# A change to a kernel

A Trainium2 kernel in raw Bass. Each change is traced through the code before it is run; then its result is given, and at the end why.

## The inputs

From the reference program:

~~~python
D_MODEL = 1024
BATCH = 1
SEQ = 128
DEPTH = 2
DEC_BATCH = 1
DEC_SEQ = 256
PAST_LEN = 128
GRID_W = 64
N_EVEN = (DEPTH + 1) // 2
N_ODD = DEPTH // 2
H_A = 4
DK_A = D_MODEL // 16
DV_A = D_MODEL // 8
GK_RANK = 16
GATE_TEMP = 16.0
H_B = 4
DK_B = D_MODEL // 16
DV_B = D_MODEL // 8
CHUNK = 64
REC_SIZES = (H_A * DK_A, H_A * DK_A, H_A * DV_A, H_A * DV_A, H_B * DK_B, H_B * DK_B, H_B * DV_B, H_B * DV_B, 2 * GK_RANK, 4 * H_B)
REC_IN = sum(REC_SIZES)
REC_OUT = H_A * DV_A + H_B * DV_B
HY_ORDER = 2
HY_EMB = 33
HY_BANDS = (HY_EMB - 1) // 2
HY_FFN = 64
HY_TARGET = 1e-2
HY_FAST_PCT = 0.3
HY_SLOW_PCT = 1.5
HY_MAX_DECAY = abs(math.log(HY_TARGET)) / HY_FAST_PCT
HY_MIN_DECAY = abs(math.log(HY_TARGET)) / HY_SLOW_PCT
N_GROUPS = 4
EXP_PER_GROUP = 4
N_EXPERTS = N_GROUPS * EXP_PER_GROUP
TOP_K = 2
D_EXPERT = D_MODEL // 2
N_MOD = 6
POS_THETA = 10000.0
EPS = 1e-6
kernel_name = 'hybrid_prefix_diffusion_gla_mlstm_hyena_hmoe'
~~~

The reference program's inputs, by name, type and shape:

~~~text
x_prompt: float32 [1, 128, 1024]
x_sample: float32 [1, 256, 1024]
state_gla: float32 [1, 1, 2, 4, 64, 128]
state_mlstm_c: float32 [1, 1, 2, 4, 64, 128]
state_mlstm_n: float32 [1, 1, 2, 4, 64]
state_mlstm_m: float32 [1, 1, 2, 4]
c: float32 [1, 1024]
c_ctx: float32 [1024]
norm1_w: float32 [2, 1024]
norm2_w: float32 [2, 1024]
norm_f_w: float32 [1024]
ada_w: float32 [2, 1024, 6144]
ada_b: float32 [2, 6144]
rec_w_in: float32 [1, 1024, 3120]
gla_gk_w: float32 [1, 2, 16, 256]
gla_gk_b: float32 [1, 2, 256]
mlstm_gate_b: float32 [1, 2, 2, 4]
gla_norm_w: float32 [1, 128]
mlstm_norm_w: float32 [1, 128]
rec_w_out: float32 [1, 1024, 1024]
hy_w_in: float32 [1, 1024, 3072]
hy_conv_w: float32 [1, 3, 3072]
hy_f_w1: float32 [1, 33, 64]
hy_f_b1: float32 [1, 64]
hy_f_freq1: float32 [1, 64]
hy_f_w2: float32 [1, 64, 64]
hy_f_b2: float32 [1, 64]
hy_f_freq2: float32 [1, 64]
hy_f_w3: float32 [1, 64, 4096]
hy_f_bias: float32 [1, 2, 1024]
hy_w_out: float32 [1, 1024, 1024]
moe_w_group: float32 [2, 1024, 4]
moe_b_group: float32 [2, 4]
moe_w_router: float32 [2, 1024, 16]
moe_b_router: float32 [2, 16]
moe_w_gate: float32 [2, 16, 1024, 512]
moe_w_up: float32 [2, 16, 1024, 512]
moe_w_down: float32 [2, 16, 512, 1024]
~~~

## The kernel

This version passes the check below. Parts that the changes do not touch are left out, as marked.

~~~python
import math
from contextlib import ExitStack
import numpy as np
import concourse.bass as bass
from concourse import mybir
F32 = mybir.dt.float32
U32 = mybir.dt.uint32
I32 = mybir.dt.int32
ALU = mybir.AluOpType
ACT = mybir.ActivationFunctionType
AX = mybir.AxisListType
P = 128
# ... lines 13 to 15 left out
T = LP + LS
# ... lines 17 to 46 left out
def tables():
# ... lines 48 to 85 left out
    return dict(t_common=common, t_rec=rec, t_hy=hy, t_emb=np.ascontiguousarray(emb), t_decay=dec, t_pos=pos)
def build(nc, A, O):
    ctx = ExitStack()
    with ctx:
# ... lines 90 to 92 left out
        def S(name):
            if name not in semaphores:
                semaphores[name] = ctx.enter_context(nc.semaphore(name))
            return semaphores[name]
# ... lines 97 to 125 left out
                self.at, self.high = 0, 0
            def get(self, n, high=False, parts=P):
                if high:
                    a, self.high = self.high, self.high + n
                    assert self.high <= 2 * SLOT, self.high
                    return ring[0:parts, 4:6, :].rearrange("p a b -> p (a b)")[:, a:a + n]
                a, self.at = self.at, self.at + n
                assert self.at <= WORK, self.at
                return work[0:parts, a:a + n]
        bank_uses = [0] * 8
        jobs = {}
        turn = [0]
        def claim(key, bank=None, keep=()):
            if bank is None:
                while turn[0] % 8 in keep:
                    turn[0] += 1
                bank = turn[0] % 8
                turn[0] += 1
            bank_uses[bank] += 1
            jobs[key] = (bank, bank_uses[bank])
            return bank
        bank_full = [S(f"bank{b}_full") for b in range(8)]
        bank_free = [S(f"bank{b}_free") for b in range(8)]
        def bank(key):
            return ps[jobs[key][0]]
        def opened(eng, key):
            b, use = jobs[key]
            if use > 1:
                eng.wait_ge(bank_free[b], use - 1)
        def full(eng, key):
            b, use = jobs[key]
            eng.wait_ge(bank_full[b], use)
        def done(ins, key):
            ins.then_inc(bank_full[jobs[key][0]], 1)
        def free(ins, key):
            ins.then_inc(bank_free[jobs[key][0]], 1)
        claim("vec", 7)
        ADA_BANK = 6
        def claim_ada(l, pair):
            claim(("adam", l, pair), ADA_BANK)
            claim(("adac", l, pair), ADA_BANK)
        for j in range(NT):
            for hf in range(2):
                claim(("x", j, hf), (2 * j + hf) % 5)
        MODS = ["rec", "moe0", "hy", "moe1"]
        UMODS = ["rec", "hy"]
        claim(("ss", "rec"), 5)
        for l in range(2):
            for pair in range(3):
                claim_ada(l, pair)
# ... lines 176 to 185 stand in the diff
            for j in range(NT):
                claim((n, j), keep=held)
        for k in range(4):
            claim(("keT", k), keep=held)
        for d in range(2):
            for j in range(NT):
                claim(("A", d, j), keep=held)
        for d in range(2):
            claim(("kv", d, 0), keep=held)
        for d in range(2):
            claim(("kv", d, 1), keep=held)
        for j in range(NT):
            claim(("oa", j), keep=held)
        claim("mtok", keep=held)
        held = (ADA_BANK, 7)
        claim("qk0", 7)
        claim("kbt", keep=held)
        for h in range(H):
            claim(("qk", h), keep=held)
            for d in range(2):
                claim(("nM", d, h), keep=held)
        for d in range(2):
            claim(("C", d))
        for j in range(NT):
            for d in range(2):
                for hp in range(2):
                    claim(("num", j, d, hp))
        claim("shw", 7)
        for j in range(NT):
            for hf in range(2):
                claim(("mixT", j, hf), 2 * j + hf)
        claim(("rt", 0), 7)
        claim(("rs", 0), 6)
        for m in range(DC):
            claim(("ro", m), m % 6)
            if m == 2:
                claim("f1", 5)
            if m == 5:
                claim("f2", 1)
        KEEP_AT = list(range(8, 14))
        def claim_moe(l):
            claim(("rtt", l), 1)
            for j in range(NT):
                for hf in range(2):
                    claim(("xt", l, j, hf), (2, 3, 4, 5, 6, 0)[2 * j + hf])
            claim(("pos", l), 7)
            for p in range(NE):
                for h in range(2):
                    claim((l, p, "X", h), 6 + h)
                if l == 1 and p - 1 in KEEP_AT:
# ... lines 236 to 299 left out
        REC_ORDER = [(0, ("qka", 3)), (3, ("qkb", 3)), (1, ("va", 2)), (4, ("vb", 2)), (2, ("ra", 2)), (5, ("ob", 2))]
# ... lines 301 to 354 left out
        qkb = a.get(4 * T).rearrange("p (m t) -> p m t", m=4)
# ... lines 356 to 358 left out
        trec = a.get(10 * P)
        mneg = [trec[:, 0:512], trec[:, 512:1024]]
        amask = [trec[:, 1024:1152].bitcast(U32), trec[:, 1152:1280].bitcast(U32)]
        wg = trec.rearrange("p (k n) -> p k n", k=DC)
# ... lines 363 to 559 left out
                    load(item)
                    for n in range(4):
                        sp.dma_start(ring[64:65, 0, n * D:(n + 1) * D], A["hy_f_bias"][0, n // 2:n // 2 + 1, :]).then_inc(S("w3_row_loaded"), 16)
                store(NE - 2)
                store(NE - 1)
                overflow_sp(l)
                for j in range(NT):
                    sp.wait_ge(S(f"token_rows_{j}"), 32 * (l + 1))
            def overflow_sp(l):
                sp.wait_ge(S("overflow_flag"), l + 1)
                over = sp.value_load(flag[0:1, 0:1], min_val=0, max_val=T + CAP - CAP2)
                with sp.If(over > CAP):
                    sp.nop().then_inc(S(f"over{l}_y_stored"), 16)
                    sp.wait_ge(S(f"over{l}_x_ready"), 1)
                    for c in range(OVF):
                        with sp.Fori(0, NE) as e:
                            n = e + NE * c
                            sp.wait_ge(S(f"over{l}_y_stored"), 16 * n + 16)
                            sp.dma_start(ug[:, 0, :], x_dram[ROWS:, :].rearrange("(e s) d -> e s d", s=P)[e + c * NE]).then_inc(S(f"over{l}_rows"), 16)
                            for kind in range(3):
                                k = 8 if kind < 2 else 4
                                sp.dma_start(ring[:, 1 + kind, :].rearrange("p (k n) -> p k n", k=k),
                                             moe_src(l, kind, e)).then_inc(S(f"over{l}_loaded"), 16)
                            sp.wait_ge(S(f"over{l}_y"), n + 1)
                            sp.dma_start(y_dram[ROWS:, :].rearrange("(e s) d -> e s d", s=P)[e + c * NE],
                                         yov).then_inc(S(f"over{l}_y_stored"), 16)
                    sp.wait_ge(S(f"over{l}_y_stored"), 16 * NE * OVF + 16)
                with sp.Else():
                    sp.nop()
                sp.nop()
            sp.dma_start(x_in[:, 0, :], A["x_prompt"][0]).then_inc(S("x_loaded"), 16)
            sp.dma_start(x_in[:, 1:3, :], A["x_sample"][0].rearrange("(j p) d -> p j d", p=P)).then_inc(S("x_loaded"), 16)
            sp.dma_start(pos_in, A["t_pos"].rearrange("(j p) d -> p j d", p=P)).then_inc(S("x_loaded"), 16)
            for item in order:
                if item[0] == "load":
                    load(item)
                else:
                    moe_loads(item[1])
            for j in range(NT):
                sp.wait_ge(S("out_rows"), j + 1)
                dst = O[0][0] if j == 0 else O[1][0, (j - 1) * P:j * P, :]
                sp.dma_start(dst, x_out[:, j, :]).then_inc(S("y_out_stored"), 16)
            sp.wait_ge(S("y_out_stored"), 16 * NT)
        @block.gpsimd
        def _(pool):
            def clear(ap, name):
                pool.memset(ap, 0.0).then_inc(S(name), 1)
            clear(wg, "wg_cleared")
            clear(zeros[:], "zeros_cleared")
            clear(gkw, "gkw_cleared")
# ... lines 610 to 616 stand in the diff
            pool.dma_start(wg[:, :, 0:32], w_in[:, :, base - 32:base]).then_inc(S("wg_loaded"), 16)
            for q in range(4):
                typ, d = q // 2, q % 2
                pool.dma_start(wg[:, :, 32 + 32 * q:36 + 32 * q],
                               w_in[:, :, base + 8 * d + 4 * typ:base + 8 * d + 4 * typ + 4]).then_inc(S("wg_loaded"), 16)
            pool.wait_ge(S("gkw_cleared"), 1)
            for d in range(2):
                pool.dma_start(gkw[16 * d:16 * d + 16, 256 * d:256 * d + 256], A["gla_gk_w"][0, d]).then_inc(S("rec_small_loaded"), 16)
            pool.wait_ge(S("mcol_cleared"), 1)
            for d in range(2):
                for typ in range(2):
                    pool.dma_start(mcol[32 * d:32 * d + 4, typ:typ + 1],
                                   A["mlstm_gate_b"][0, d, typ].rearrange("(h o) -> h o", o=1)).then_inc(S("rec_small_loaded"), 16)
                pool.dma_start(mcol[32 * d:32 * d + 4, 2:3],
                               A["state_mlstm_m"][0, 0, d].rearrange("(h o) -> h o", o=1)).then_inc(S("rec_small_loaded"), 16)
            pool.dma_start(m0b, A["state_mlstm_m"][0, 0].rearrange("d h -> (d h)").partition_broadcast(P)).then_inc(S("rec_small_loaded"), 16)
            pool.dma_start(gnw[:, 0:DV], A["gla_norm_w"][0].partition_broadcast(P)).then_inc(S("rec_small_loaded"), 16)
            pool.dma_start(gnw[:, DV:], A["mlstm_norm_w"][0].partition_broadcast(P)).then_inc(S("rec_small_loaded"), 16)
            for d in range(2):
                for kc in range(2):
                    pool.dma_start(S0[:, d, kc, :], A["state_gla"][0, 0, d, 2 * kc:2 * kc + 2].rearrange("h k v -> (h k) v")).then_inc(S("rec_small_loaded"), 16)
                    pool.dma_start(C0[:, d, kc, 0:DV], A["state_mlstm_c"][0, 0, d, 2 * kc:2 * kc + 2].rearrange("h k v -> (h k) v")).then_inc(S("rec_small_loaded"), 16)
                    pool.dma_start(C0[:, d, kc, DV:], A["state_mlstm_n"][0, 0, d, 2 * kc:2 * kc + 2].rearrange("h (k o) -> (h k) o", o=1)).then_inc(S("rec_small_loaded"), 16)
            for l in range(2):
                pool.dma_start(wr[:, :, l, 0:NG], A["moe_w_group"][l].rearrange("(k p) n -> p k n", p=P)).then_inc(S("router_loaded"), 16)
                pool.dma_start(wr[:, :, l, NG:], A["moe_w_router"][l].rearrange("(k p) n -> p k n", p=P)).then_inc(S("router_loaded"), 16)
                pool.dma_start(b20[:, l, 0:NG], A["moe_b_group"][l].partition_broadcast(P)).then_inc(S("router_loaded"), 16)
# ... lines 644 to 650 stand in the diff
                pool.dma_start(x_dram[a0:a0 + p_ * n, :].rearrange("(p a) (h n) -> p (a h) n", p=p_, n=512),
                               bc(zeros[0:p_].unsqueeze(1), [p_, 2 * n, 512])).then_inc(S("x_rows_cleared"), 16)
            pool.wait_ge(S("gla_exp"), 2)
            evacuated(pool, ("qka", 3))
            for d in range(2):
                pool.tensor_tensor(ek[:, 2 * d:2 * d + 2, :], ek[:, 2 * d:2 * d + 2, :], qka[:, 2:4, :],
                                   ALU.mult).then_inc(S("ke"), 1)
            for d in range(2):
                evacuated(pool, ("kv", d, 0))
                for kc in range(2):
                    pool.dma_start(O[2][0, 0, d, 2 * kc:2 * kc + 2].rearrange("h k v -> (h k) v"), S1[:, d, kc, :]).then_inc(S("states_stored"), 16)
            pool.wait_ge(S("qin_exp"), 8)
            evacuated(pool, ("qkb", 1))
            for d in range(2):
                pool.tensor_tensor(qin[:, d, :, :], qin[:, d, :, :], qkb[:, 0:2, P:T], ALU.mult).then_inc(S("qin"), 1)
            for d in range(2):
                evacuated(pool, ("C", d))
                for kc in range(2):
                    pool.dma_start(O[3][0, 0, d, 2 * kc:2 * kc + 2].rearrange("h k v -> (h k) v"), Cout[:, d, kc * 129:kc * 129 + DV]).then_inc(S("states_stored"), 16)
                    pool.dma_start(O[4][0, 0, d, 2 * kc:2 * kc + 2].rearrange("h (k o) -> (h k) o", o=1), Cout[:, d, kc * 129 + DV:kc * 129 + DV + 1]).then_inc(S("states_stored"), 16)
                at = (LP - 1, 0)[d]
                pool.wait_ge(S("m_rows"), 1)
                pool.dma_start(O[5][0, 0, d].rearrange("(h o) -> h o", o=1), g36[32 * d:32 * d + 4, 2, at:at + 1]).then_inc(S("states_stored"), 16)
            pool.wait_ge(S("states_stored"), 16 * 14)
            full(pool, ("mixT", NT - 1, 1))
            for dst, src in (
                (embT, A["t_emb"]), (hw1, A["hy_f_w1"][0]), (hw2, A["hy_f_w2"][0]),
                (fprm[:, 0:1], A["hy_f_b1"].rearrange("o (n c) -> (o n) c", c=1)),
                (fprm[:, 1:2], A["hy_f_freq1"].rearrange("o (n c) -> (o n) c", c=1)),
                (fprm[:, 2:3], A["hy_f_b2"].rearrange("o (n c) -> (o n) c", c=1)),
                (fprm[:, 3:4], A["hy_f_freq2"].rearrange("o (n c) -> (o n) c", c=1)),
            ):
                pool.dma_start(dst, src).then_inc(S("hy_small_loaded"), 16)
            pool.dma_start(thy, A["t_hy"]).then_inc(S("dft_loaded"), 16)
            pool.dma_start(dcy, A["t_decay"].rearrange("(j p) n -> p j n", p=P)).then_inc(S("decay_loaded"), 16)
            pool.memset(h2T[64:65, :], 0.0).then_inc(S("h2_row"), 1)
            pool.wait_ge(S("h2_row"), 1)
            for a0, _ in SEQS:
                pool.memset(h2T[64:65, a0:a0 + 1], 1.0).then_inc(S("h2_row"), 1)
            def shift_rows(l):
                pool.wait_ge(S("mod_rows_stored"), 32 * (l + 1))
                pool.wait_ge(S("h2_row"), 3)
                pool.dma_start(shift_in[:, 0:2, :].rearrange("p v d -> p (v d)"),
                               shift_dram[l].rearrange("v d -> (v d)").partition_broadcast(P)).then_inc(S("mod_rows_loaded"), 16)
                pool.dma_start(shift_in[:, 2, :], A["ada_b"][l, 3 * D:4 * D].partition_broadcast(P)).then_inc(S("mod_rows_loaded"), 16)
                pool.wait_ge(S("mod_rows_loaded"), 32 * (l + 1))
                for v in range(2):
                    pool.tensor_tensor(shift_bc[:, v, :].rearrange("p (k m r) -> p m r k", k=DC, m=DC),
                                       shift_in[:, v, :].rearrange("p (m r k) -> p m r k", m=DC, k=DC),
                                       shift_in[:, 2, :].rearrange("p (m r k) -> p m r k", m=DC, k=DC), ALU.add).then_inc(S("mod_rows_ready"), 1)
# ... lines 701 to 771 left out
        def _(act):
# ... lines 773 to 779 left out
                (vrows[0:8, 0, :], A["c_ctx"].rearrange("(a b) -> a b", b=P)),
                (vrows[8:16, 0, :], A["c"].rearrange("o (a b) -> (o a) b", b=P)),
                (vrows[16:32, 0, :], A["norm1_w"].rearrange("l (a b) -> (l a) b", b=P)),
                (vrows[32:48, 0, :], A["norm2_w"].rearrange("l (a b) -> (l a) b", b=P)),
                (vrows[48:56, 0, :], A["norm_f_w"].rearrange("(a b) -> a b", b=P)),
                (vrows[56:60, 0, :], A["gla_gk_b"].rearrange("o d (a b) -> (o d a) b", b=P)),
                (vrows[0:96, 1, :], A["ada_b"].rearrange("l (a b) -> (l a) b", b=P)),
                (vrows[0:72, 2, :], A["hy_conv_w"].rearrange("o t (a b) -> (o t a) b", b=P)),
            ):
                act.dma_start(dst, src).then_inc(S("vec_rows_loaded"), 16)
            act.preload_act_table(ACT.Silu)
            def ada_rows(l, pair):
                full(act, ("adam", l, pair))
                if l or pair:
                    full(act, ("adac", l - (pair == 0), (pair - 1) % 3))
                if pair == 2 or l and pair == 0:
                    act.wait_ge(S("mod_rows_stored"), 32 * (l + (pair == 2)))
                free(act.copy(adar, bank(("adam", l, pair))[:]), ("adam", l, pair))
                if pair == 1:
                    evacuated(act, ("adam", l, pair))
                    for hf in range(2):
                        act.dma_start(shift_dram[l, :, hf * 512:(hf + 1) * 512], adar[64 + 32 * hf:66 + 32 * hf, :]).then_inc(S("mod_rows_stored"), 16)
                if l == 1 and pair == 2:
                    evacuated(act, ("adam", l, pair))
                    for hf in range(2):
                        act.dma_start(gate_dram[:, hf * 512:(hf + 1) * 512], adar[64 + 32 * hf:66 + 32 * hf, :]).then_inc(S("mod_rows_stored"), 16)
            for j in range(NT):
                full(act, ("x", j, 0))
                free(act.copy(xT[:, 0:4, j * P:(j + 1) * P], bank(("x", j, 0))[:].rearrange("p (n t) -> p n t", n=4)), ("x", j, 0))
            def square_part(name, m):
                x_ready(act, name, m)
                act.activation(squares[name][:, m, :], xT[:, m, :], ACT.Square).then_inc(S("squares"), 1)
            def square(name):
                for m in range(DC):
                    square_part(name, m)
            def root(name):
                full(act, ("ss", name))
                act.wait_ge(S("eps_set"), 1)
                free(act.activation(rstd[:], bank(("ss", name))[:, 0:T], ACT.Sqrt, bias=eps[:, 0:1], scale=1.0 / D), ("ss", name))
            def modulate(name):
                root(name)
                for m in range(DC):
                    add_shift(act, name, m)
            evacuated(act, "vec")
            act.wait_ge(S("silc_cleared"), 1)
            act.activation(silc[:, :, 0:2].rearrange("p k v -> p v k"), vecT[:, 0:2 * DC].rearrange("p (v k) -> p v k", v=2),
                           ACT.Silu).then_inc(S("silu_c"), 1)
            square("rec")
            root("rec")
            ada_rows(0, 0)
# ... lines 830 to 839 stand in the diff
                act.activation(gt[:, m, :], bank(("glog", m))[:, 0:T], ACT.Abs, bias=col(V_GKB + m)).then_inc(S("glog_abs"), 1)
            act.wait_ge(S("mlstm_f"), 1)
            act.wait_ge(S("rec_small_loaded"), 16 * REC_SMALL)
            act.activation(g36[:, 2, :], g36[:, 1, :], ACT.Abs, bias=mcol[0:36, 1:2]).then_inc(S("f_abs"), 1)
            act.wait_ge(S("glog_abs"), 4)
            chain(act.activation(gt, gt, ACT.Exp, scale=-1.0))
            act.activation(gt, gt, ACT.Ln, bias=ones[:, 0:1]).then_inc(S("gla_ln"), 1)
            act.wait_ge(S("f_abs"), 1)
            chain(act.activation(g36[:, 2, :], g36[:, 2, :], ACT.Exp, scale=-1.0))
            act.activation(g36[:, 2, :], g36[:, 2, :], ACT.Ln, bias=ones[0:36, 0:1]).then_inc(S("mlstm_ln"), 1)
            act.wait_ge(S("gla_diff"), 1)
            act.activation(eq, gt, ACT.Exp, scale=1.0 / 16).then_inc(S("gla_exp"), 1)
            act.activation(ek, gt, ACT.Exp, scale=-1.0 / 16).then_inc(S("gla_exp"), 1)
            act.activation(fexp, fcol, ACT.Exp, scale=1.0 / 16).then_inc(S("gla_fexp"), 1)
            ada_rows(1, 0)
            for j in range(NT):
                full(act, ("ra", j))
                free(act.activation(mix_tok[:, j, 0:512], bank(("ra", j))[:], ACT.Silu), ("ra", j))
            ada_rows(1, 1)
            for j in range(NT):
                full(act, ("ob", j))
                free(act.activation(mix_tok[:, j, 512:], bank(("ob", j))[:], ACT.Sigmoid), ("ob", j))
            for k in range(4):
                full(act, ("keT", k))
                free(act.copy(ke_s[:, 2 * k:2 * k + 2, :], bank(("keT", k))[:, 0:2 * P].rearrange("p (a n) -> p a n", a=2)), ("keT", k))
            act.wait_ge(S("gla_fexp"), 1)
            for d in range(2):
                full(act, ("kv", d, 0))
                for kc in range(2):
                    ins = act.activation(S1[:, d, kc, :], bank(("kv", d, 0))[:, kc * DV:(kc + 1) * DV], ACT.Copy,
                                         scale=fexp[:, 2 * d + kc, 2:3])
                free(ins, ("kv", d, 0))
            ada_rows(1, 2)
            for j in range(NT):
                full(act, ("oa", j))
                act.activation(osq[:, j, :], bank(("oa", j))[:], ACT.Square).then_inc(S("gla_squares"), 1)
            full(act, "mtok")
            act.copy(atok, bank("mtok")[:, 0:108].rearrange("p (j c) -> p j c", j=NT)).then_inc(S("atok"), 1)
            free(act.activation(emt, bank("mtok")[:, 108:216].rearrange("p (j c) -> p j c", j=NT), ACT.Exp), "mtok")
            for j in range(NT):
                full(act, ("oa", j))
            full(act, "kbt")
            free(act.copy(kbt, bank("kbt")[:, 0:2 * P].rearrange("p (a n) -> p a n", a=2)), "kbt")
            for h in range(H):
                kc, r0 = h // 2, (h % 2) * DK
                for d in range(2):
                    c = 4 * d + h
                    full(act, ("nM", d, h))
                    act.activation(qin[r0:r0 + DK, d, kc, :], bank(("nM", d, h))[r0:r0 + DK, P:T], ACT.Exp,
                                   bias=m0b[r0:r0 + DK, c:c + 1]).then_inc(S("qin_exp"), 1)
# ... lines 890 to 1020 left out
        def _(v):
# ... lines 1022 to 1030 left out
            v.tensor_tensor(x_in[:, 1:3, :], x_in[:, 1:3, :], pos_in, ALU.add).then_inc(S("x_pos"), 1)
            for j in range(NT):
                full(v, ("x", j, 1))
                free(v.tensor_copy(xT[:, 4:8, j * P:(j + 1) * P], bank(("x", j, 1))[:].rearrange("p (n t) -> p n t", n=4)), ("x", j, 1))
            full(v, "vec")
            free(v.tensor_copy(vecT[:], bank("vec")[:, 0:V_ALL]), "vec")
            def ada_cols(l, pair):
                key = ("adac", l, pair)
                at = V_ADA + l * NMOD * DC + 2 * DC * pair
                full(v, key)
                rows = bank(key)[:].rearrange("p (m q r) -> p m q r", m=4, q=4)[:, :, :, 0:2]
                bias = vecT[:, at:at + 2 * DC].rearrange("p (q m) -> p m q", m=4).unsqueeze(3)
                out = ada[:, l, 2 * DC * pair:2 * DC * (pair + 1), :].rearrange("p (q m) v -> p m q v", m=4)
                free(v.tensor_tensor(out, rows, bc(bias, [P, 4, 4, 2]), ALU.add), key)
            def gains(name):
                l, part = MODV[name]
                evacuated(v, ("adac", l, (part + 1) // 2))
                if name != "rec":
                    v.wait_ge(S("xn"), UMODS.index(name) * DC)
                    v.wait_ge(S("u_chunks"), DC)
                v.scalar_tensor_tensor(mA[:], ada[:, l, (part + 1) * DC:(part + 2) * DC, :], 1.0,
                                       bc(vecT[:, NVEC[name]:NVEC[name] + DC].unsqueeze(2), [P, DC, 2]),
                                       ALU.add, ALU.mult).then_inc(S("mA_ready"), 1)
                v.wait_ge(S("mA_ready"), UMODS.index(name) + 1)
            def modulate(name):
                s = squares[name]
                gains(name)
                evacuated(v, ("ss", name))
                chain(v.reciprocal(rstd[:], rstd[:]))
                for m in range(DC):
                    for q, (a0, a1) in enumerate(SEQS):
                        ins = v.scalar_tensor_tensor(s[:, m, a0:a1], xT[:, m, a0:a1], mA[:, m, q:q + 1], rstd[:, a0:a1],
                                                     ALU.mult, ALU.mult)
                    ins.then_inc(S("xn"), 1)
            def residual(key, m, l, part):
                full(v, key)
                for q, (a0, a1) in enumerate(SEQS):
                    ins = v.scalar_tensor_tensor(xT[:, m, a0:a1], bank(key)[:, a0:a1], mod(l, part, m, q),
                                                 xT[:, m, a0:a1], ALU.mult, ALU.add)
                free(ins, key)
            evacuated(v, ("ss", "rec"))
            chain(v.reciprocal(rstd[:], rstd[:]))
            for m in range(DC):
                v.tensor_tensor(sq[:, m, :], xT[:, m, :], rstd[:], ALU.mult).then_inc(S("xn"), 1)
            ada_cols(0, 0)
            gains("rec")
            v.wait_ge(S("xn"), DC)
            for m in range(DC):
                for q, (a0, a1) in enumerate(SEQS):
                    ins = v.tensor_scalar(uT[:, m, a0:a1], sq[:, m, a0:a1], mA[:, m, q:q + 1], mod(0, 0, m, q), ALU.mult, ALU.add)
                ins.then_inc(S("u_chunks"), 1)
# ... lines 1082 to 1087 stand in the diff
            full(v, "mg")
            v.wait_ge(S("g36_cleared"), 1)
            v.tensor_copy(g36[:, 0, :], bank("mg")[0:36, 0:T])
            v.tensor_copy(g36[:, 1, :], bank("mg")[64:100, 0:T]).then_inc(S("mlstm_f"), 1)
            v.wait_ge(S("mlstm_f"), 1)
# ... lines 1093 to 1101 stand in the diff
                full(v, ("glog", m))
                v.wait_ge(S("glog_abs"), m + 1)
                free(v.tensor_scalar(B_[:, m, :], bank(("glog", m))[:, 0:T], col(V_GKB + m), 0.0, ALU.add, ALU.min), ("glog", m))
            ada_cols(0, 2)
            v.wait_ge(S("gla_ln"), 1)
            evacuated(v, ("glog", 3))
            chain(v.tensor_tensor(B_, B_, gt, ALU.subtract))
            for m in range(4):
                for a0, a1 in SEQS:
                    src, dst = B_[:, m, a0:a1], gt[:, m, a0:a1]
                    if m >= 2:
                        src, dst = src[:, ::-1], dst[:, ::-1]
                    ins = v.tensor_tensor_scan(dst, bc(ones[:, 0:1], [P, a1 - a0]), src, 0.0, ALU.mult, ALU.add)
            chain(ins)
            v.tensor_copy(refs[:, 0:2, :], gt[:, 0:2, 63::P])
            chain(v.tensor_copy(refs[:, 2:4, :], gt[:, 2:4, 64::P]))
            for d, (first, second, end) in enumerate(((1, 2, LP - 1), (2, 1, 0))):
                r = refs[:, 2 * d:2 * d + 2, :]
                fc = fcol[:, 2 * d:2 * d + 2, :]
                v.tensor_copy(fc[:, :, 0:1], r[:, :, first:first + 1])
                v.tensor_tensor(fc[:, :, 1:2], r[:, :, second:second + 1], r[:, :, first:first + 1], ALU.subtract)
                ins = v.tensor_tensor(fc[:, :, 2:3], gt[:, 2 * d:2 * d + 2, end:end + 1], r[:, :, 0:1], ALU.subtract)
            chain(ins)
            v.tensor_tensor(gt.rearrange("p m (j t) -> p (m j) t", j=NT), gt.rearrange("p m (j t) -> p (m j) t", j=NT),
                            bc(refs.rearrange("p m j -> p (m j)").unsqueeze(2), [P, 4 * NT, P]),
                            ALU.subtract).then_inc(S("gla_diff"), 1)
            for j in range(NT):
                full(v, ("va", j))
                free(v.tensor_copy(va[:, j, :], bank(("va", j))[:]), ("va", j))
            for j in range(NT):
                full(v, ("vb", j))
                free(v.tensor_copy(vb[:, j, :, 0:DV], bank(("vb", j))[:].rearrange("p (h n) -> p h n", h=H)), ("vb", j))
            ada_cols(1, 0)
            v.wait_ge(S("mlstm_ln"), 1)
            chain(v.tensor_scalar(g36[:, 1, :], g36[:, 1, :], mcol[0:36, 1:2], 0.0, ALU.add, ALU.min))
            chain(v.tensor_tensor(g36[:, 1, :], g36[:, 1, :], g36[:, 2, :], ALU.subtract))
            def scans(src, dst, op, init):
                for d in range(2):
                    for q, (a0, a1) in enumerate(SEQS):
                        r = slice(32 * d, 32 * d + 4)
                        s_, d_ = g36[r, src, a0:a1], g36[r, dst, a0:a1]
                        if d:
                            s_, d_ = s_[:, ::-1], d_[:, ::-1]
                        ins = v.tensor_tensor_scan(d_, bc(ones[r, 0:1], [4, a1 - a0]), s_, init(r, q), ALU.mult, op)
                chain(ins)
            scans(1, 3, ALU.add, lambda r, q: 0.0)
            chain(v.tensor_tensor(g36[:, 4, :], g36[:, 0, :], g36[:, 3, :], ALU.subtract))
            scans(4, 5, ALU.max, lambda r, q: 0.0 if q == 0 else mcol[r, 2:3])
            chain(v.tensor_scalar(g36[:, 5, :], g36[:, 5, :], -1.0, None, ALU.mult))
            v.tensor_tensor(g36[:, 2, :], g36[:, 3, :], g36[:, 5, :], ALU.subtract)
# ... lines 1152 to 1161 left out
            ada_cols(1, 1)
            v.wait_ge(S("A_cleared"), 1)
            v.wait_ge(S("rec_tables_loaded"), 16)
# ... lines 1165 to 1182 left out
            ada_cols(1, 2)
# ... lines 1184 to 1566 left out
        def _(pe):
# ... lines 1568 to 1584 left out
            def ada_mm(l, j):
                key, two = ("adam", l, j // 4), j % 4
                w = loaded(pe, ("ada", l, j)).rearrange("p (k n) -> p k n", k=2)
                if two == 0:
                    opened(pe, key)
                for k in range(2):
                    for q in range(4):
                        ins = pe.matmul(bank(key)[32 * q:32 * q + 32, :], silc[:, 2 * two + k, :], w[:, k, q * 512:(q + 1) * 512],
                                        start=(two == 0 and k == 0), stop=(two == 3 and k == 1))
                if two == 3:
                    done(ins, key)
                else:
                    ins.then_inc(S("ada_halves"), 1)
            def ada_tr(l, pair):
                evacuated(pe, ("adam", l, pair))
                transposes(("adac", l, pair), [(m * P, adar[:, m * P:(m + 1) * P]) for m in range(4)])
# ... lines 1601 to 1606 left out
                ins = pe.matmul(bank(key)[:, 0:T], ones[:], squares[name][:, m, :], start=(m == 0), stop=(m == DC - 1))
                if m == DC - 1:
                    done(ins, key)
            def sumsq(name):
                for m in range(DC):
                    sumsq_part(name, m)
            def route_part(l, m):
                key, sums = ("rt", l), ("rs", l)
                if m == 0:
                    opened(pe, key)
                    opened(pe, sums)
                    pe.wait_ge(S("ones_set"), 1)
                    pe.wait_ge(S("route_weights"), l + 1)
                evacuated(pe, (("ro", "ho")[l], m))
                for j in range(NT):
                    ins = pe.matmul(bank(key)[32 * j:32 * j + 32, 0:P], wrm[:, min(j, 1), m, :], xT[:, m, j * P:(j + 1) * P],
                                    start=(m == 0), stop=(m == DC - 1))
                if m == DC - 1:
                    done(ins, key)
                pe.wait_ge(S("squares"), (1 + 2 * l) * DC + m + 1)
                for j in range(NT):
                    ins = pe.matmul(bank(sums)[32 * j:32 * j + 32, 0:P], ones[:, 0:32], msq[:, m, j * P:(j + 1) * P],
                                    start=(m == 0), stop=(m == DC - 1))
                if m == DC - 1:
                    done(ins, sums)
            def all_u(name):
                for m in range(DC):
                    u_ready(pe, name, m)
            def wide(key, w, rows=P, fresh=None):
                opened(pe, key)
                for k in range(DC):
                    if fresh is not None:
                        u_ready(pe, fresh, k)
                    ins = pe.matmul(bank(key)[0:rows, 0:T], w(k), uT[:, k, :], start=(k == 0), stop=(k == DC - 1))
                done(ins, key)
            pe.wait_ge(S("x_loaded"), 48)
            for j in range(NT):
                if j == 1:
                    pe.wait_ge(S("x_pos"), 1)
                for hf in range(2):
                    transposes(("x", j, hf), [(n * P, x_in[:, j, (4 * hf + n) * P:(4 * hf + n + 1) * P]) for n in range(4)])
            pe.wait_ge(S("vec_rows_loaded"), 16 * 8)
            transposes("vec", [(0, vrows[0:60, 0, :]), (V_ADA, vrows[0:96, 1, :]), (V_CONV, vrows[0:72, 2, :])])
            pe.wait_ge(S("silu_c"), 1)
            ada_mm(0, 0)
            sumsq("rec")
            for j in range(1, 4):
                ada_mm(0, j)
            ada_tr(0, 0)
            w = loaded(pe, ("rec", 0)).rearrange("p (k n) -> p k n", k=DC)
# ... lines 1657 to 1673 stand in the diff
                opened(pe, ("glog", m))
                done(pe.matmul(bank(("glog", m))[:, 0:T], gkw[:, m * P:(m + 1) * P], gkT, start=True, stop=True), ("glog", m))
            ada_mm(0, 11)
            for name, jb in (("va", 1), ("vb", 4), ("ra", 2), ("ob", 5)):
                w = loaded(pe, ("rec", jb)).rearrange("p (k n) -> p k n", k=DC)
                for j in range(NT):
                    key = (name, j)
                    opened(pe, key)
                    done(accumulate(key, bank(key)[:], [(uT[:, k, j * P:(j + 1) * P], w[:, k, :]) for k in range(DC)]), key)
                    n = 3 * ("va", "vb", "ra", "ob").index(name) + j
                    if n == 0:
                        ada_tr(0, 2)
                    elif n in (5, 10):
                        ada_tr(1, n // 5 - 1)
                    else:
                        ada_mm(1, n - 1 - (n > 5) - (n > 10))
            def head(h):
                return h // 2, (h % 2) * DK
            pe.wait_ge(S("ke"), 2)
            for k in range(4):
                d = k // 2
                j = (0, 1 + d)[k % 2]
                transposes(("keT", k), [(kc * P, ek[:, 2 * d + kc, j * P:(j + 1) * P]) for kc in range(2)])
            ada_mm(1, 9)
            ada_mm(1, 10)
            pe.wait_ge(S("qe"), 2)
            for d in range(2):
                for j in range(NT):
                    key = ("A", d, j)
                    opened(pe, key)
                    t = slice(j * P, (j + 1) * P)
                    for h in (0, 2, 1, 3):
                        kc, r0 = head(h)
                        if h == 1:
                            settle(ins)
                        ins = pe.matmul(bank(key)[:, h * P:(h + 1) * P], ek[r0:r0 + DK, 2 * d + kc, t],
                                        eq[r0:r0 + DK, 2 * d + kc, t], start=True, stop=True)
                    done(ins, key)
            ada_mm(1, 11)
            for w_ in range(2):
                for d in range(2):
                    key = ("kv", d, w_)
                    k = 2 * d + w_
                    j = (0, (1, 2)[d])[w_]
                    evacuated(pe, ("keT", k))
                    evacuated(pe, ("va", j))
                    opened(pe, key)
                    for h in range(H):
                        kc, r0 = head(h)
                        ins = pe.matmul(bank(key)[r0:r0 + DK, kc * DV:(kc + 1) * DV], ke_s[:, 2 * k + kc, r0:r0 + DK],
# ... lines 1724 to 1748 left out
            ada_tr(1, 2)
            for m in range(4):
                evacuated(pe, ("qkb", m))
            opened(pe, "qk0")
            for h in (0, 2, 1, 3):
# ... lines 1754 to 1756 left out
                ins = pe.matmul(bank("qk0")[:, h * P:(h + 1) * P], qkb[r0:r0 + DK, 2 + kc, 0:P], qkb[r0:r0 + DK, kc, 0:P], start=True, stop=True)
            done(ins, "qk0")
            transposes("kbt", [(kc * P, qkb[:, 2 + kc, 0:P]) for kc in range(2)])
            for h in range(H):
                kc, r0 = head(h)
                opened(pe, ("qk", h))
                for s in range(2):
                    ins = pe.matmul(bank(("qk", h))[:, s * LS:(s + 1) * LS], qkb[r0:r0 + DK, 2 + kc, (s + 1) * P:(s + 2) * P],
                                    qkb[r0:r0 + DK, kc, P:T], start=True, stop=True)
# ... lines 1766 to 1815 left out
            for jb in range(2):
                w = loaded(pe, ("ro", jb)).rearrange("p (k n) -> p k n", k=DC)
                for mm in range(4):
                    m = 4 * jb + mm
                    wide(("ro", m), lambda k: w[:, k, mm * P:(mm + 1) * P])
# ... lines 1821 to 2028 left out
            for m in range(3 * DC):
                if m % 4 == 0:
                    w = loaded(pe, ("hin", m // 4)).rearrange("p (k n) -> p k n", k=DC)
                wide(("z", m), lambda k: w[:, k, (m % 4) * P:(m % 4 + 1) * P], fresh="hy" if m == 0 else None)
# ... lines 2033 to 2107 left out
    arrays, A = {}, {}
# ... lines 2109 to 2111 left out
        A[name] = nc.dram_tensor(f"in_{name}", a.shape, mybir.dt.from_np(a.dtype), kind="ExternalInput").ap()
# ... lines 2113 to 2116 left out
~~~

## The check

Each version is built for the chip and then run in the instruction-level simulator with its race detector on. The run must end, and the outputs must be finite and agree with the reference within bounds. A version can fail by a data race, a semaphore race, a deadlock, NaN or inf, wrong values, a read of memory that it has not written, or a refusal by the build. The simulator fills memory that was never written with NaN and refuses most reads of bytes that still belong to an earlier tile.

## Change 1, to the kernel above

~~~diff
--- before.py
+++ after.py
@@ -176,10 +176,10 @@
         held = (ADA_BANK,)
         for m in range(4):
             claim(("qka", m), keep=held)
+        for m in range(4):
+            claim(("qkb", m), keep=held)
         claim("gk", keep=held)
         claim("mg", keep=held)
-        for m in range(4):
-            claim(("qkb", m), keep=held)
         for m in range(4):
             claim(("glog", m), keep=held)
         for n in ("va", "vb", "ra", "ob"):
@@ -610,7 +610,7 @@
             clear(g36, "g36_cleared")
             clear(mcol, "mcol_cleared")
             pool.memset(vb[:, :, :, DV:DV + 1], 1.0).then_inc(S("vb_ones"), 1)
-            pool.wait_ge(S("slot3_loaded"), 16)
+            pool.wait_ge(S("slot2_loaded"), 32)
             pool.wait_ge(S("wg_cleared"), 1)
             w_in = A["rec_w_in"][0].rearrange("(k p) n -> p k n", p=P)
             base = w_in.shape[2] - 16
@@ -644,7 +644,6 @@
                 pool.dma_start(b20[:, l, NG:], A["moe_b_router"][l].partition_broadcast(P)).then_inc(S("router_loaded"), 16)
             full(pool, "mg")
             pool.dma_start(trec, A["t_rec"]).then_inc(S("rec_tables_loaded"), 16)
-            full(pool, ("qkb", 3))
             clear(A_sb, "A_cleared")
             pool.wait_ge(S("zeros_cleared"), 1)
             for a0, p_, n in ((0, P, ROWS // P), (ROWS // P * P, ROWS % P, 1)):
@@ -830,10 +829,10 @@
             for m in range(2):
                 full(act, ("qka", m))
                 free(act.activation(qka[:, m, :], bank(("qka", m))[:, 0:T], ACT.Copy, scale=DK ** -0.5), ("qka", m))
-            ada_rows(0, 1)
             for m in range(2):
                 full(act, ("qkb", m))
                 free(act.activation(qkb[:, m, :], bank(("qkb", m))[:, 0:T], ACT.Copy, scale=DK ** -0.5), ("qkb", m))
+            ada_rows(0, 1)
             ada_rows(0, 2)
             for m in range(4):
                 full(act, ("glog", m))
@@ -1082,6 +1081,9 @@
             for m in range(2, 4):
                 full(v, ("qka", m))
                 free(v.tensor_copy(qka[:, m, :], bank(("qka", m))[:, 0:T]), ("qka", m))
+            for m in range(2, 4):
+                full(v, ("qkb", m))
+                free(v.tensor_copy(qkb[:, m, :], bank(("qkb", m))[:, 0:T]), ("qkb", m))
             full(v, "gk")
             v.wait_ge(S("gkw_cleared"), 1)
             free(v.tensor_copy(gkT, bank("gk")[0:32, 0:T]), "gk")
@@ -1093,9 +1095,6 @@
             v.wait_ge(S("rec_small_loaded"), 16 * REC_SMALL)
             free(v.tensor_scalar(g36[:, 0, :], g36[:, 0, :], mcol[0:36, 0:1], None, ALU.add), "mg")
             ada_cols(0, 1)
-            for m in range(2, 4):
-                full(v, ("qkb", m))
-                free(v.tensor_copy(qkb[:, m, :], bank(("qkb", m))[:, 0:T]), ("qkb", m))
             for m in range(DC):
                 u_ready(v, "rec", m)
             for m in range(4):
@@ -1657,17 +1656,18 @@
             for m in range(4):
                 wide(("qka", m), lambda k: w[:, k, m * P:(m + 1) * P], fresh="rec" if m == 0 else None)
             ada_mm(0, 4)
-            pe.wait_ge(S("wg_loaded"), 16 * 5)
-            wide("gk", lambda k: wg[:, k, 0:32], 32)
-            ada_mm(0, 5)
-            wide("mg", lambda k: wg[:, k, 32:160])
-            ada_mm(0, 6)
             w = loaded(pe, ("rec", 3)).rearrange("p (k n) -> p k n", k=DC)
             for m in range(4):
                 wide(("qkb", m), lambda k: w[:, k, m * P:(m + 1) * P])
-                ada_mm(0, 7 + m)
-                if m == 0:
-                    ada_tr(0, 1)
+                if m < 3:
+                    ada_mm(0, 5 + m)
+            pe.wait_ge(S("wg_loaded"), 16 * 5)
+            wide("gk", lambda k: wg[:, k, 0:32], 32)
+            ada_tr(0, 1)
+            ada_mm(0, 8)
+            ada_mm(0, 9)
+            wide("mg", lambda k: wg[:, k, 32:160])
+            ada_mm(0, 10)
             evacuated(pe, "gk")
             pe.wait_ge(S("rec_small_loaded"), 16 * REC_SMALL)
             for m in range(4):
~~~

### Trace

1. The diff, hunk by hunk.
 - Claims: `("qkb", m)` is now claimed before `"gk"` and `"mg"`, so PSUM banks and use counts move.
 - Pool: the wait ahead of the `wg` DMAs becomes `slot2_loaded` 32 instead of `slot3_loaded` 16.
 - Pool: `full(pool, ("qkb", 3))` ahead of `clear(A_sb, ...)` is removed.
 - ScalarE: `ada_rows(0, 1)` moves behind the copies of qkb 0 and 1.
 - VectorE: the copies of qkb 2 and 3 move up, ahead of `full(v, "gk")`; the old place behind `ada_cols(0, 1)` is deleted.
 - TensorE: new order is qka, ada 4, qkb 0, ada 5, qkb 1, ada 6, qkb 2, ada 7, qkb 3, gk, `ada_tr(0, 1)`, ada 8, ada 9, mg, ada 10, then glog. Bank 6 and `wg_loaded` are involved.

2. Banks. `turn` starts at 0, since every earlier claim names its bank, and bank 6 is skipped. Old: qka 0,1,2,3; gk 4; mg 5; qkb 7,0,1,2; glog 3,4,5,7. New: qka 0,1,2,3; qkb 4,5,7,0; gk 1; mg 2; glog 3,4,5,7. Both end at the same turn, so `va` still begins at bank 0 and later claims are unchanged.

3. Does each new first use find its bank freed?
 - qkb 0 on bank 4 follows x(2,0), freed by the ScalarE copy.
 - qkb 1 on bank 5 follows `("ss","rec")`, freed in `root`.
 - qkb 2 on bank 7 follows "vec", freed by VectorE.
 - qkb 3 on bank 0 is use 4 after x(0,0), x(2,1) and qka 0; it waits for 3 frees, the last from ScalarE's qka 0 copy.
 - gk on bank 1 follows qka 1, and mg on bank 2 follows qka 2.
 - All of these frees sit earlier in their engines' programs than anything needing gk or mg, so PSUM reuse is ordered by `opened`.

4. Pool's removed wait. Could `A_sb` be cleared too early? `full(pool, "mg")` remains in front. mg is now issued after qkb 3 on TensorE, and the Trainium skill states that matmuls start and complete in program order. So `bank_full[2]` reaching mg's use implies the qkb matmuls have completed. The removed wait is covered.

5. Pool's changed wait. `slot2_loaded` 32 asks for the second fill of slot 2. The load order and slot assignment are left out, so which item that is cannot be read. Before this wait Pool has issued its clears of `wg`, `zeros`, `gkw`, `g36`, `mcol` and `vb_ones`; no printed Pool line between it and `full(pool, "mg")` feeds TensorE's first ada matmuls. The printed lines show no cycle here, though the ring itself is unseen.

6. The load order on the SP queue is not touched by the printed diff, while TensorE now takes `("rec", 3)` before ada 5 and 6. Whether the ring holds enough slots to tolerate that depends on lines left out. Not decided.

7. VectorE's qkb copies: qkb 2 and 3 are produced on TensorE before gk, so VectorE's new order (qka 2,3; qkb 2,3; gk) matches. ScalarE takes qka 0,1, then qkb 0,1, then `ada_rows(0, 1)`. TensorE reaches qkb 1 without needing `ada_rows(0, 1)`: ada 5, 6 and 7 have `two` = 1, 2, 3 and call no `opened`. ada 7 then does `done(ins, key)` for adam(0,1). No loop so far.

8. Bank 6 next. `claim_ada` gives adam(0,0) use 1, adac(0,0) use 2, adam(0,1) use 3, adac(0,1) use 4, adam(0,2) use 5. The x claims use banks 0 to 4 only, so nothing precedes them. After gk, `ada_tr(0, 1)` does `evacuated(pe, ("adam", 0, 1))`, which ScalarE satisfies through `ada_rows(0, 1)`. Its guard there, `full(act, ("adac", 0, 0))`, was met by `ada_tr(0, 0)` much earlier. The transposes fill adac(0,1).

9. Then `ada_mm(0, 8)`: `key = ("adam", 0, 2)` and `two = 8 % 4 = 0`, so `opened(pe, key)` runs `eng.wait_ge(bank_free[b], use - 1)`, i.e. bank_free[6] >= 4. The frees in order are `ada_rows(0, 0)` = 1, `ada_cols(0, 0)` = 2, `ada_rows(0, 1)` = 3, `ada_cols(0, 1)` = 4. Could anything else supply the fourth? The next ScalarE free on bank 6 is `ada_rows(0, 2)`, which needs adam(0,2) full, the very group being opened. So only VectorE's `ada_cols(0, 1)` can.

10. Where does VectorE reach `ada_cols(0, 1)`? After the gk copy comes `full(v, "mg")`, then the two `g36` copies, `v.wait_ge(S("mlstm_f"), 1)`, the `rec_small_loaded` wait, the `tensor_scalar` that frees mg, and only then `ada_cols(0, 1)`. `full(v, "mg")` needs bank_full[2] >= 3 (x(1,0), qka 2, mg). That third increment comes from `wide("mg", ...)`, which TensorE issues after `ada_mm(0, 8)` and `ada_mm(0, 9)`.

11. Does some reordering break this? Waits hold each engine's own stream, and the Trainium skill allows TensorE only to pull weight loads ahead, with matmuls in program order. So TensorE stands at bank_free[6] >= 4 with the count at 3, and VectorE stands at bank_full[2] >= 3 with the count at 2. In the old code mg was issued before `ada_mm(0, 6)`, so VectorE could pass `full(v, "mg")` and reach `ada_cols(0, 1)` before TensorE's ada 8 needed it. The cycle is new.

12. The others stop behind it: ScalarE reaches `ada_rows(0, 2)` and waits for adam(0,2), and Pool waits at `full(pool, "mg")`.

13. Weighing: the bank renumbering and the removed Pool wait hold up, and the ring order is undecidable from the printed lines. The TensorE/VectorE cycle through bank 6 and mg depends on no timing and is met on every schedule, before any output is stored. The version is forecast to deadlock at `ada_mm(0, 8)`.

Verdict before the run: it deadlocks (chance of passing: 3 in 100).

### Result

The version deadlocked.

~~~text
DeadlockException: Deadlock detected!
simulate(): machine quiescent with 40 timeline(s) still parked — deadlock:
  Core 0: ACT waits for PE, PE waits for ACT.
  The program has branches, so an instruction said to be still to come may never run.
  Core 0: ACT is stuck at I-1838 (EventSemaphore, just before kernel.py:796): bank6_full (Sem106) is 4 and must be >= 5. PE I-5140 (Matmult, kernel.py:1591) would add 1, but comes 44 i
~~~

## Trying a fix

Steps 9 to 11 found this. The printed wait, bank6_full 4 against 5, is ScalarE awaiting adam(0,2), as step 12 has it; the text is cut before TensorE's own wait. The repair must issue mg before ada 8, keeping gk and mg behind qkb.

~~~diff
--- before.py
+++ after.py
@@ -1665,7 +1665,7 @@
             wide("gk", lambda k: wg[:, k, 0:32], 32)
             ada_tr(0, 1)
+            wide("mg", lambda k: wg[:, k, 32:160])
             ada_mm(0, 8)
             ada_mm(0, 9)
-            wide("mg", lambda k: wg[:, k, 32:160])
             ada_mm(0, 10)
             evacuated(pe, "gk")
~~~

With mg filled first, VectorE passes full(v, "mg"), reaches ada_cols(0, 1) and gives bank_free[6] its fourth count, which ada 8 needs. Claims, banks and the order of the ada products stay. mg still follows qkb 3, so Pool's removed wait stays covered in the printed order. The remaining risk is an alias of A_sb or a ring release in left-out lines, which the deadlock could have hidden; a pass is more likely than not. Chance of passing: 80 in 100.

The patched version passed the check.

The run confirms that the patched version ends with outputs in bounds, and with it that the slot and `A_sb` orders that the forecast left open hold in the simulator; the patched version was not run on a chip. The patch cures the fault. It gives up ada 8 and ada 9 between gk and mg. The word "must" in the try is too strong: by the printed waits, calling `ada_cols(0, 1)` ahead of `full(v, "mg")` on VectorE would break the same cycle. `ada_mm(0, 8)` still depends on VectorE passing `full(v, "mg")` and the `rec_small_loaded` wait.

## Why change 1 failed

The rule is in the code: `opened` waits for `use - 1` frees, so a TensorE group can start only when every earlier user of its bank has freed it, and no engine that owes such a free may first wait for a matmul issued behind that group. In the original kernel `wide("mg", ...)` came before `ada_mm(0, 6)`, which protected the same VectorE order. By the code, a chip would hang too, since the waits are the same semaphores; not run.

The trace in hindsight. The forecast was right. Steps 9 and 10 decided it, and both hold. Step 12 foresaw the ScalarE wait that the message prints. The message's "PE waits for ACT" does not name VectorE, and TensorE's own wait is cut off. By the code it fits `bank_free[6]`, which ScalarE's `ada_rows(0, 2)` also increments; but that free comes only after adam(0,2), so, as step 9 says, the missing fourth free must come from VectorE's `ada_cols(0, 1)`. Moving mg alone removed the hang, which bears this out. Steps 5 and 6 left the second slot wait and the ring order open on left-out lines. A bank6_full of 4 means that `ada_tr(0, 1)` completed, hence that ("rec", 3) was loaded and the wg loads behind Pool's changed wait had arrived, so neither blocked first. The patched version passed with the new claims and both changed Pool waits in place, which agrees with steps 2 to 5.

To carry over. When matmul groups are reordered around a PSUM bank shared by several groups, count the frees that each `opened` needs and check that no engine that still owes one of them first waits for a matmul issued behind that `opened`.
